# A change to a kernel

A Trainium2 kernel in Tile. Each change is traced through the code before it is run; then its result is given, and at the end why.

## The inputs

From the reference program:

~~~python
D_MODEL = 1024
BATCH = 1
SEQ = 256
DEPTH = 1
GRID_W = 64
CTX_LEN = 256
EPS = 1e-6
POS_BASE = 10000.0
N_MOD = 6
GLA_HEADS = 4
GLA_DK = 64
GLA_DV = 128
GLA_RANK = 16
GLA_GATE_NORM = 16.0
GLA_CHUNK = 64
GLA_QK_W = GLA_HEADS * GLA_DK
GLA_V_W = GLA_HEADS * GLA_DV
HY_WIDTH = D_MODEL - GLA_V_W
HY_ORDER = 2
HY_BANDS = 16
HY_EMB = 2 * HY_BANDS + 1
HY_HIDDEN = 64
HY_SHORT = 3
HY_MIN_DECAY = math.log(1e-2) / 1.5
HY_MAX_DECAY = math.log(1e-2) / 0.3
HY_FILTER_SCALE = 0.02
PROJ_SPLITS = (GLA_QK_W, 2 * GLA_QK_W, 2 * GLA_QK_W + GLA_V_W, 2 * GLA_QK_W + 2 * GLA_V_W,
               2 * GLA_QK_W + 2 * GLA_V_W + GLA_RANK, 2 * GLA_QK_W + 2 * GLA_V_W + 2 * GLA_RANK)
D_IN = 2 * GLA_QK_W + 2 * GLA_V_W + 2 * GLA_RANK + (HY_ORDER + 1) * HY_WIDTH
N_EXPERTS = 16
EC_FACTOR = 2
D_EXPERT = 1024
DEPTH_2 = 2
HEAD_DIM = 64
H_A = D_MODEL // HEAD_DIM
KV_A = 4
G_A = H_A // KV_A
WINDOW_A = 128
BLOCK_A = 128
H_B = D_MODEL // HEAD_DIM
BLOCK_B = 64
RMS_EPS = 1e-6
def setup_inputs(seed=0):
    out = dict(first_inputs(seed))
    for name, value in second_inputs(seed + 1).items():
        if name != "x":
            out[name + "_2"] = value
    return out
def setup_inputs(seed=0):
    import zlib
    import numpy as np
    out = dict(_drawn_inputs(seed))
    spreads = {}
    factors = {'ctx': 3.085,
     'c_ctx': 4.282,
     'norm_mix_g': 4.944,
     'gla_ba_f': 6.787,
     'gla_ba_b': 7.648,
     'gla_norm_g': 8.0,
     'hy_conv_b': 3.664,
     'hy_freq': 8.0,
     'norm_ffn_g': 8.0,
     'norm_mix_2': 3.883,
     'norm_ffn_2': 3.092,
     'norm_final_2': 19.099,
     'sink_a_2': 64.0}
    for name, (base, spread) in spreads.items():
        noise = np.random.default_rng([zlib.crc32(name.encode()), seed]).standard_normal(out[name].shape)
        drawn = base * np.exp(spread * noise) if base else spread * noise
        out[name] = jnp.asarray(drawn.astype(out[name].dtype))
    for name, factor in factors.items():
        out[name] = (out[name] * factor).astype(out[name].dtype)
    return out
~~~

## The kernel

This version passes the check below. Parts that the changes do not touch are left out, as marked.

~~~python
import math
from contextlib import ExitStack
import numpy as np
import concourse.bass as bass
import concourse.tile as tile
from concourse import mybir
F32 = mybir.dt.float32
F32R = mybir.dt.float32r
U32 = mybir.dt.uint32
AF = mybir.ActivationFunctionType
ALU = mybir.AluOpType
AX = mybir.AxisListType
PSUM = bass.MemoryType.PSUM
T = 256
D = 1024
# ... lines 16 to 22 left out
    return np.ascontiguousarray(np.asarray(a), dtype=np.float32)
# ... lines 24 to 57 left out
def _tables():
    f = np.float32
    t = {}
    rows = T // 64
    r = np.repeat(np.arange(rows, dtype=f), 64)
    col = np.tile(np.arange(64, dtype=f), rows)
# ... lines 64 to 75 stand in the diff
    z = np.concatenate([tl, np.cos(fb * w), -np.sin(fb * w)], axis=-1)
    t["z"] = z.T
    deltas = np.abs(np.linspace(math.log(1e-2) / 1.5, math.log(1e-2) / 0.3, 512, dtype=f))
    t["decay"] = np.exp(-tl * deltas).reshape(2, 128, 512).transpose(1, 0, 2).reshape(128, -1)
# ... lines 80 to 82 left out
    bf = (same & (s <= u)) * 1.0
    bb = (same & (s >= u)) * 1.0
# ... lines 85 to 90 left out
    gt = ((s2 > u2) * 1.0).reshape(2, 128, 256).transpose(1, 0, 2).reshape(128, -1)
    lt = ((s2 < u2) * 1.0).reshape(2, 128, 256).transpose(1, 0, 2).reshape(128, -1)
    t["gla"] = np.concatenate([bf - ref_f, bf, bb - ref_b, bb, gf, gb, gt, lt], axis=1) / 16
    ident = np.eye(128)
    rsum = np.zeros((128, 32))
    for q in range(4):
# ... lines 97 to 103 stand in the diff
    da = np.where(dist <= 128, dist, far)
    d1 = np.where(dist <= 64, dist, far)
    d2 = np.where((dist % 4 == 0) & (dist <= 256), dist, far)
    d3 = np.where((dist % 16 == 0) & (dist <= 1024), dist, far)
    A, B = [], []
    for tt in range(2):
        rr = slice(tt * 128, tt * 128 + 128)
        A.append(da[rr])
        B.append(np.concatenate([d1[rr], d2[rr, rr], d3[rr, rr]], axis=1))
    t["dist"] = np.concatenate(A + B, axis=1)
    return {k: np.ascontiguousarray(v, dtype=f) for k, v in t.items()}
def layout(i):
# ... lines 116 to 118 left out
    at = 0
# ... lines 120 to 143 left out
    a["wout"] = _f(_chunks(_tiles(i["w_out"][0])))
# ... lines 145 to 159 left out
    gu, dn = [], []
    for l in range(2):
        g, u = i["w_gate_2"][l], i["w_up_2"][l]
        gu.append(_chunks(_tiles(np.stack([g.reshape(1024, NF, 128), u.reshape(1024, NF, 128)], axis=2).reshape(1024, -1))))
        dn.append(_chunks(_tiles(i["w_down_2"][l])))
    a["gu"] = _f(np.concatenate(gu))
    a["dn"] = _f(np.concatenate(dn))
    return a
def unlayout(o):
# ... lines 169 to 174 stand in the diff
        self.sent = []
    def ahead(self, upto):
        while len(self.sent) < min(upto, len(self.chunks)):
            src = self.chunks[len(self.sent)]
            t = self.alloc("w")
            self.nc.sync.dma_start(t[:, : src.shape[1]], src)
            self.sent.append(t)
    def get(self, n):
        self.ahead(n + self.look)
        return self.sent[n]
def build(tc, I, out, debug=None):
    with ExitStack() as es:
        _build(es, tc, tc.nc, I, out, debug or {})
def _build(es, tc, nc, I, out, debug):
    cp = es.enter_context(tc.tile_pool(name="cp", bufs=1))
# ... lines 190 to 195 left out
    V, S, G, P = nc.vector, nc.scalar, nc.gpsimd, nc.tensor
    def ps():
        return pp.tile([128, 512], F32, tag="ps", name="ps")
    def big(name, dt=F32, shape=(128, 2048)):
        return bp.tile(list(shape), dt, tag="big", name=name)
    def mid(name, dt=F32, shape=(128, 1024)):
        return sp.tile(list(shape), dt, tag="mid", name=name)
    def hlf(name, dt=F32, shape=(128, 512)):
        return kp.tile(list(shape), dt, tag="half", name=name)
    def sml(name, dt=F32, shape=(128, 256)):
        return tp.tile(list(shape), dt, tag="sml", name=name)
    def few(name, n):
        return mp.tile([128, n], F32, tag="few%d" % n, name=name)
    def r(ap):
        return ap.bitcast(F32)
# ... lines 211 to 213 left out
    order = []
    where = {}
    def add(name, arr, lo, hi):
# ... lines 217 to 225 stand in the diff
    add("qkva", I["qkva"], 0, 6)
    add("outa", I["outa"], 0, 4)
    add("gu0", I["gu"], 0, NF)
    add("dn0", I["dn"], 0, 11)
    for j in range(8):
        add("qkb%d" % j, I["qkb"], 3 * j, 3 * j + 3)
# ... lines 232 to 234 left out
    add("dn1", I["dn"], 11, 22)
    st = Stream(nc, big, order, 4)
    def load(t, name, src=None):
        nc.sync.dma_start(t, I[name] if src is None else src)
        return t
# ... lines 240 to 270 stand in the diff
    V.memset(eps, EPS)
    modx = cp.tile([128, 48], F32, name="modx")
    modc = cp.tile([128, 16], F32, name="modc")
    def rsqrt(dst, src, scale):
        S.activation(dst, src, AF.Ln, bias=eps, scale=scale)
        S.activation(dst, dst, AF.Exp, scale=-0.5)
        return dst
    def total(ssum):
        p = ps()
        P.matmul(p[:, :T], ones, ssum, start=True, stop=True)
        return p[:, :T]
# ... lines 282 to 296 stand in the diff
        P.matmul(o, a[1], b[0], start=False, stop=stop)
    def tilew(parts, i):
        hi, lo = parts[i // 8]
        j = (i % 8) * 128
        return hi[:, j:j + 128], lo[:, j:j + 128]
    def hk(hs, k, a=0, b=T):
        return hs[k // 4][:, k % 4, 0, a:b], hs[k // 4][:, k % 4, 1, a:b]
    def hs_tiles(name, n=8):
        return [big("%s%d" % (name, i), F32R, (128, 4, 2, T)) for i in range(-(-n // 4))]
    sc = cp.tile([128, 8, 32], F32, name="sc")
# ... lines 307 to 335 stand in the diff
        rs = rsqrt(sml("rs"), total(ss), 1.0 / D)
# ... lines 337 to 344 stand in the diff
        hs = hs_tiles(name)
        for k in range(0, 8, 2):
            h = hlf("h", F32, (128, 2, T))
            for q in range(2):
                E.tensor_scalar(h[:, q], xn[:, T * (k + q):T * (k + q) + T], ge[:, k + q:k + q + 1],
                                mod[:, k + q:k + q + 1], ALU.mult, ALU.add)
# ... lines 351 to 427 stand in the diff
        for k in range(8):
            hi, lo = w[k // 4]
# ... lines 430 to 449 stand in the diff
                    hi, lo = w[kk // 2]
# ... lines 451 to 459 stand in the diff
        p = ps()
        for d in range(2):
            sts = range(tt, 2) if d == 0 else range(0, tt + 1)
            for q in sts:
                P.matmul(p[:, 256 * d:256 * d + 256], gl(d, q, tt), la["c"][:, q, 256 * d:256 * d + 256],
                         start=(q == sts[0]), stop=(q == sts[-1]))
# ... lines 466 to 472 stand in the diff
            hi, lo = w[k // 4]
# ... lines 474 to 489 stand in the diff
        for m in range(2):
            P.transpose(p[:, 128 * m:128 * m + 128], kT[:, m, 128 * tt:128 * tt + 128], ident)
        ktd = sml("ktd")
# ... lines 493 to 506 left out
        for v, src in ((2, kT), (0, qT)):
# ... lines 508 to 534 left out
        for tt in range(2):
# ... lines 536 to 554 left out
    def scores(d):
        mk = maskf if d == 0 else maskb
        for hp in range(2):
            p = ps()
            rr = slice(64 * hp, 64 * hp + 64)
            for tt in range(2):
                for h2 in range(2):
                    o = 256 * tt + 128 * h2
                    cc = slice(128 * tt, 128 * tt + 128)
                    P.matmul(p[:, o:o + 128], E[d][rr, h2, 2, cc], E[d][rr, h2, 0, cc], start=True, stop=True)
# ... lines 565 to 573 stand in the diff
        state_step(m // 2)
    G.tensor_add(scm[0], scm[0], scm[1])
    state_step(2)
    to_tc(0)
# ... lines 578 to 584 stand in the diff
                hi, lo = w[kk // 2]
# ... lines 586 to 592 stand in the diff
        for h in range(4):
            P.matmul(po[tt][:, 128 * h:128 * h + 128], scm[0][:, tt, h, :], vx[:, tt, 128 * h:128 * h + 128],
# ... lines 595 to 600 left out
                             sst[:, n if d == 0 else 3 - n, d, h // 2, :], start=False, stop=(h == 3 and d == 1))
        for h in range(4):
# ... lines 603 to 608 stand in the diff
            V.scalar_tensor_tensor(gs[:, tt, cs], po[tt][:, cs], r8[:, 4 * tt + h:4 * tt + h + 1], gs[:, tt, cs],
                                   ALU.mult, ALU.mult)
    yT = [big("yT%d" % i, F32R, (128, 4, 2, T)) for i in range(2)]
    for h in range(4):
        p = ps()
        for tt in range(2):
# ... lines 615 to 617 left out
    def spectrum(src, o, half):
        cs = slice(256 * half, 256 * half + 256)
        pu = [ps(), ps()]
        for z in range(2):
            for ft in range(2):
                for tt in range(2):
                    P.matmul(pu[z][:, 256 * ft:256 * ft + 256], dft[:, z, tt, 128 * ft:128 * ft + 128],
                             src[:, tt, cs], start=(tt == 0), stop=(tt == 1))
        kr, ks = spec[o][:, 0, :, cs], spec[o][:, 1, :, cs]
        ur, us = (q.rearrange("p (a b) -> p a b", a=2) for q in pu)
        y = mid("Y", F32, (128, 2, 2, 256))
        for z, (a, b, op) in enumerate(((kr, ks, ALU.subtract), (ks, kr, ALU.add))):
            t = hlf("Yt", F32, (128, 2, 256))
            V.tensor_mul(y[:, z], ur, a)
            V.tensor_mul(t, us, b)
# ... lines 633 to 645 stand in the diff
    for half in range(2):
        p = ps()
# ... lines 648 to 709 stand in the diff
    V.reciprocal(den, den)
    for tt in range(2):
        V.tensor_scalar(aff[:, tt, :], aff[:, tt, :], den[:, tt:tt + 1], None, ALU.mult)
    p = ps()
    for tt in range(2):
# ... lines 715 to 720 stand in the diff
        V.match_replace(wk, m8, wk, -1.0)
    V.tensor_scalar(wk, wk, 0.0, None, ALU.is_lt)
    p = ps()
    for tt in range(2):
        P.transpose(p[:, 16 * tt:16 * tt + 16], wk[:, 128 * tt:128 * tt + 128], ident[:16, :16])
    mt = cp.tile([128, 2, 16], F32, name="mt")
    V.tensor_copy(mt.rearrange("p a b -> p (a b)"), p[:, :32])
    p = ps()
    for tt in range(2):
        for q in range(tt + 1):
# ... lines 731 to 749 stand in the diff
        for tt in range(2):
# ... lines 751 to 757 stand in the diff
            self.g, self.pre = g, pre
            self.hs = hs_tiles("hs")
            self.acc = {}
        def add(self, name, sq):
            if name in self.acc:
                a = sml("ssq")
                G.tensor_add(a, self.acc[name], sq)
                sq = a
            self.acc[name] = sq
        def put(self, k, xk):
            hi, lo = hk(self.hs, k)
# ... lines 769 to 777 left out
        def finish(self, cols):
            shapes = [("row", sml("rs"), T)] + ([("col", few("rc", 2), 2)] if cols else [])
            self.r1 = {}
            for kind, dst, n in shapes:
# ... lines 782 to 791 left out
                if self.pre is not None:
# ... lines 793 to 799 left out
                    dst = dst2
# ... lines 801 to 809 left out
    for e in range(NEXP):
        pwT = sml("pwT")
        p = ps()
        for tt in range(2):
# ... lines 814 to 818 left out
        gu = ps()
# ... lines 820 to 836 left out
        for n in range(4):
            w = st.get(where["down%d" % e] + n)
            for kk in range(2):
                k = 2 * n + kk
                q = k % 4
                for dh in range(2):
                    P.matmul(y2[dh][32 * q:32 * q + 32, :], hT[:, k % 2, 32 * (k // 2):32 * (k // 2) + 32],
                             w[:, 1024 * kk + 512 * dh:1024 * kk + 512 * dh + 512], start=(k < 4), stop=(k >= 4))
        ye = mid("ye", F32, (128, 2, 512))
        S.copy(ye[:, 0], y2[0])
# ... lines 847 to 852 stand in the diff
            P.matmul(p[:, :T], ye[:, m // 4, 128 * (m % 4):128 * (m % 4) + 128], pwT, start=True, stop=True)
            V.scalar_tensor_tensor(acc[:, m, :], p[:, :T], modx[:, 40 + m:41 + m], acc[:, m, :], ALU.mult, ALU.add)
            if feed is not None:
                feed.put(m, acc[:, m, :])
    dump("x2", acc)
    dist = big("dist", F32, (128, 512 + 1024))
    load(dist, "dist")
    feed.finish(True)
    for k in range(8):
        V.scalar_tensor_tensor(x[:, k, :], x[:, k, :], vcol("gfin", k), feed.r1["row"], ALU.mult, ALU.mult)
    dump("xb2", x)
# ... lines 864 to 875 stand in the diff
        for ks in (range(0, late), range(late, nk)):
            while step is not None and live and ks.start == late:
                step()
            for o, first in items:
                for k in ks:
                    mm3(o, tw(first + k), hk(hs, k), k == 0, k == nk - 1)
# ... lines 882 to 888 stand in the diff
            o = [ps()[:, :T] for _ in range(n)]
            group(tw, hs, [(o[i], (m + i) * nk) for i in range(n)], nk, late if m == 0 else None, step)
            for i in range(n):
                xk = x[:, m + i, :]
                if scale is None:
                    V.tensor_add(xk, xk, o[i])
                else:
                    t = sml("t")
                    V.tensor_mul(t, o[i], scale)
                    V.tensor_add(xk, xk, t)
                if feed is not None:
                    feed.put(m + i, xk)
            m += n
# ... lines 902 to 908 stand in the diff
            if f == 0:
                feed.finish(False)
            sg = sml("sg")
            V.tensor_mul(sg, pg_, feed.row)
            S.activation(sg, sg, AF.Silu)
# ... lines 914 to 922 left out
    def attend(j, heads, W, score, values, ao, sink, wait):
        neg, den = few("neg", 4), few("dn4", 4)
        prob = big("prob", F32, (128, 4, 512))
        for tt in range(2):
# ... lines 927 to 945 left out
        for _ in range(wait):
# ... lines 947 to 949 left out
        for hl in range(2):
# ... lines 951 to 962 left out
        for _ in zip(*gens):
            pass
        hi, lo = hk(ao, j)
        S.copy(hi, o[:, :T])
        V.tensor_sub(lo, o[:, :T], r(hi))
        done.append(j)
        yield
    def step():
        for g in list(live):
            if next(g, "end") == "end":
# ... lines 973 to 984 stand in the diff
        for k in range(8):
            hi, lo = w[k // 4]
            c = (k % 4) * 256
            mm3(p[:, :256], hk(hs, k, 128 * tt, 128 * tt + 128), (hi[:, c:c + 256], lo[:, c:c + 256]), k == 0, k == 7)
        S.mul(vA[:, tt, :], p[:, :256], feed.col[:, tt:tt + 1])
# ... lines 990 to 1009 left out
    nxt = Feed(lambda k: vcol("gf0", k))
# ... lines 1011 to 1013 left out
    nxt = Feed(lambda k: vcol("gm1", k))
# ... lines 1015 to 1017 left out
    hs = feed.hs
    ao = hs_tiles("ao")
    done.clear()
    def attend_b(j, qk, vb):
        def score(p, hl, tt):
            rr = slice(64 * hl, 64 * hl + 64)
            tw = slice(128 * tt, 128 * tt + 128)
# ... lines 1025 to 1027 left out
        def values(oo, hl, pT):
# ... lines 1029 to 1031 left out
            for g in (1, 2):
                for tt in range(2):
                    P.matmul(oo[:, 128 * tt:128 * tt + 128], vb[:, tt, 128 * g + 64 * hl:128 * g + 64 * hl + 64],
                             pT[:, 1, 256 * (g - 1) + 128 * tt:256 * (g - 1) + 128 * tt + 128],
                             start=False, stop=(g == 2 and tt == 1))
                    yield
# ... lines 1038 to 1044 stand in the diff
            if j == 0 and m == 0:
                feed.finish(True)
            V.tensor_mul(qk[:, m, :], p, feed.row)
            step()
# ... lines 1049 to 1064 stand in the diff
        live.append(attend_b(j, qk, vb))
    nxt = Feed(lambda k: vcol("gf1", k))
    project("outb", ao, 8, nxt, None, step, len(done))
    dump("xB", x)
    feed = nxt
    nxt = Feed(lambda k: vcol("gfin2", k))
# ... lines 1071 to 1092 left out
~~~

## The check

Each version is built for the chip and then run in the instruction-level simulator with its race detector on. The run must end, and the outputs must be finite and agree with the reference within bounds. A version can fail by a data race, a semaphore race, a deadlock, NaN or inf, wrong values, a read of memory that it has not written, or a refusal by the build. The simulator fills memory that was never written with NaN and refuses most reads of bytes that still belong to an earlier tile. Tile gives a tile its slot at its first write; tiles of one tag take their slots in the order in which the code first writes them, while other ready work may be reordered; a deadlock over slots is found when the kernel is built.

## Change 1, to the kernel above

~~~diff
--- before.py
+++ after.py
@@ -64,12 +64,13 @@
     omega = (1.0 / (f(10000.0) ** (np.arange(256, dtype=f) / f(256)))).astype(f)
     er, ec = r[:, None] * omega, col[:, None] * omega
     pos = np.concatenate([np.sin(er), np.cos(er), np.sin(ec), np.cos(ec)], axis=-1).astype(f)
-    t["pos"] = pos.T.reshape(8, 128, T).transpose(1, 0, 2).reshape(128, -1)
+    pt = pos.T.reshape(8, 128, 4, 64).transpose(1, 0, 2, 3)
+    t["pos"] = np.concatenate([pt[:, :4, :, 0].reshape(128, -1), pt[:, 4:, 0, :].reshape(128, -1)], axis=1)
     n = np.arange(256, dtype=np.float64)
     ang = 2 * np.pi * ((n[:, None] * n[None, :]) % 511) / 511
-    wgt = np.where(n == 0, 1.0, 2.0)[:, None] / 511
-    mats = [np.cos(ang), np.sin(ang), wgt * np.cos(ang), wgt * np.sin(ang)]
+    mats = [np.cos(ang), np.sin(ang)]
     t["dft"] = np.stack([m.reshape(2, 128, 256) for m in mats]).transpose(2, 0, 1, 3).reshape(128, -1)
+    wgt = (np.where(n == 0, 1.0, 2.0) / 511).reshape(2, 128).T
     tl = np.linspace(0.0, 1.0, T, dtype=f)[:, None]
     w = (f(2.0 * math.pi) * np.arange(T, dtype=f)[:, None] / f(T)).astype(f)
     fb = np.linspace(1e-4, 15, 16, dtype=f)[None, :]
@@ -97,7 +98,7 @@
         rsum[32 * q + np.arange(32), np.arange(32)] = 1.0
     iota = np.broadcast_to(np.arange(32)[None, :] / 16.0, (128, 32))
     t["misc"] = np.concatenate(
-        [ident, bf, bb, rsum, iota], axis=1)
+        [ident, bf, bb, rsum, iota, wgt], axis=1)
     tok = (4 * np.arange(64)[None, :] + np.arange(4)[:, None]).reshape(-1)
     dist = np.abs(tok[:, None] - tok[None, :]).astype(np.float64)
     far = 1e30
@@ -169,6 +170,7 @@
     o = np.asarray(o).reshape(128, 8, 4, 64)
     return np.ascontiguousarray(o.transpose(3, 2, 1, 0).reshape(1, T, D))
 LOOK1, LOOK2, LOOK3 = 8, 13, 4
+LNEXP = "natural_log_exp_and_others"
 class Stream:
     def __init__(self, nc, alloc, chunks, look):
         self.nc, self.alloc, self.chunks, self.look = nc, alloc, chunks, look
@@ -217,9 +219,12 @@
         where[name] = len(order)
         order.extend(arr[n] for n in range(lo, hi))
     add("ada0", I["ada"], 0, 8)
-    add("win", I["win"], 0, 12)
-    add("ada1", I["ada"], 8, 24)
+    add("win", I["win"], 0, 8)
+    add("ada4", I["ada"], 8, 10)
+    add("win8", I["win"], 8, 12)
+    add("ada5", I["ada"], 10, 20)
     add("wout", I["wout"], 0, 4)
+    add("ada10", I["ada"], 20, 24)
     for e in range(NEXP):
         for n in ("gate", "up", "down"):
             add("%s%d" % (n, e), I["e_" + n], 4 * e, 4 * e + 4)
@@ -240,31 +245,32 @@
     vec = load(cp.tile([128, I["vec"].shape[1]], F32, name="vec"), "vec")
     wa33 = load(mid("wa33", F32, (33, 512 + 256 + 64)), "wa33")
     w2 = load(sml("w2", F32, (64, 64)), "w64", I["w64"][:, :64])
-    st.ahead(1)
-    xT = big("xT", F32, (128, 8, T))
-    xf = load(xT.rearrange("p a b -> p (a b)"), "xT")
-    pos = load(big("pos"), "pos")
-    st.ahead(3)
+    misc = load(cp.tile([128, 450], F32, name="misc"), "misc")
     w3 = load(big("w3", F32, (64, 2048)), "w64", I["w64"][:, 64:])
     dec = mid("dec", F32, (128, 2, 512))
     load(dec.rearrange("p a b -> p (a b)"), "decay")
     hyb = load(mid("hyb", F32, (1, 1024)), "hybias")
-    misc = load(cp.tile([128, 448], F32, name="misc"), "misc")
+    st.ahead(2)
+    xT = big("xT", F32, (128, 8, T))
+    xf = load(xT.rearrange("p a b -> p (a b)"), "xT")
+    pos = load(hlf("pos", F32, (128, 16 + 256)), "pos")
     st.ahead(4)
-    cx = load(big("cx"), "ctxT")
-    dft = big("dft", F32, (128, 4, 2, 256))
+    dft = mid("dft", F32, (128, 2, 2, 256))
     load(dft.rearrange("p a b c -> p (a b c)"), "dft")
-    wain = cp.tile([128, 8, 32], F32, name="wain")
-    load(wain.rearrange("p a b -> p (a b)"), "wa_in")
-    gla = load(big("gla", F32, (128, 6 * 128 + 1024)), "gla")
-    wrt = cp.tile([128, 8, 16], F32, name="wrt")
-    load(wrt.rearrange("p a b -> p (a b)"), "router")
+    def late_loads():
+        cx = load(big("cx"), "ctxT")
+        wain = hlf("wain", F32, (128, 8, 32))
+        load(wain.rearrange("p a b -> p (a b)"), "wa_in")
+        gla = load(big("gla", F32, (128, 6 * 128 + 1024)), "gla")
+        wrt = cp.tile([128, 8, 16], F32, name="wrt")
+        load(wrt.rearrange("p a b -> p (a b)"), "router")
+        return cx, wain, gla, wrt
     def vcol(name, k=0, n=1):
         a = VEC[name][0] + k
         return vec[:, a:a + n]
     ident = misc[:, 0:128]
     maskf, maskb = misc[:, 128:256], misc[:, 256:384]
-    rsum, iota = misc[:, 384:416], misc[:, 416:448]
+    rsum, iota, wgt = misc[:, 384:416], misc[:, 416:448], misc[:, 448:450]
     ones = cp.tile([128, 128], F32, name="ones")
     V.memset(ones, 1.0)
     eps = cp.tile([128, 1], F32, name="eps")
@@ -282,15 +288,23 @@
     def split(dst, src):
         S.copy(dst[0], src)
         V.tensor_sub(dst[1], src, r(dst[0]))
-    def wsplit(n, size=2048):
-        w = st.get(n)
-        res = []
-        for a in range(0, size, 1024):
-            b = min(a + 1024, size)
-            hl = big("whl", F32R, (128, 2, 1024))
-            split((hl[:, 0, :b - a], hl[:, 1, :b - a]), w[:, a:b])
-            res.append((hl[:, 0], hl[:, 1]))
-        return res
+    split_parts = {}
+    def pre(n):
+        if n not in split_parts:
+            w = st.get(n)
+            size = order[n].shape[1]
+            split_parts[n] = []
+            step = 1024 if size == 2048 else size // 2
+            for a in range(0, size, step):
+                b = a + step
+                hl = big("whl", F32R, (128, 2, 1024))
+                split((hl[:, 0, :b - a], hl[:, 1, :b - a]), w[:, a:b])
+                split_parts[n].append((hl[:, 0], hl[:, 1]))
+    def wsplit(n, nxt=None):
+        pre(n)
+        if nxt is not None:
+            pre(nxt)
+        return split_parts.pop(n)
     def mm3(o, a, b, start, stop):
         P.matmul(o, a[0], b[0], start=start, stop=False)
         P.matmul(o, a[0], b[1], start=False, stop=False)
@@ -307,29 +321,78 @@
     V.memset(sc, 0.0)
     S.activation(sc[:, :, 0:1], vcol("c", 0, 8).unsqueeze(2), AF.Silu)
     S.activation(sc[:, :, 1:2], vcol("cctx", 0, 8).unsqueeze(2), AF.Silu)
-    def ada(first, n0, n1):
-        pm = ps()
-        for n in range(n0, n1):
-            pa = ps()
-            for kh in range(2):
-                w = st.get(where[first] + 2 * n + kh)
-                for kk in range(4):
-                    P.matmul(pa[32 * kk:32 * kk + 32, :], sc[:, 4 * kh + kk, :], w[:, 512 * kk:512 * kk + 512],
-                             start=(kh == 0), stop=(kh == 1))
-            sa = hlf("sa")
-            S.copy(sa, pa)
-            for cb in range(4):
-                j = 4 * (n - n0) + cb
-                P.matmul(pm[:, 2 * j:2 * j + 2], sa[:, 128 * cb:128 * cb + 128], rsum[:, 0:2], start=True, stop=True)
-        m = 4 * (n1 - n0)
-        v = pm[:, :2 * m].rearrange("p (a b) -> p a b", b=2)
-        V.tensor_add(modx[:, 4 * n0:4 * n1].unsqueeze(2), v[:, :, 0:1], vcol("bada", 4 * n0, m).unsqueeze(2))
-        if n0 == 0:
-            V.tensor_add(modc.unsqueeze(2), v[:, :, 1:2], vcol("bada", 0, 16).unsqueeze(2))
-    where["ada1"] -= 8
-    ada("ada0", 0, 4)
-    V.tensor_add(xf, xf, pos)
-    def xnorm(src, dst, name):
+    def ada(n, first):
+        pa, pm = ps(), ps()
+        for kh in range(2):
+            w = st.get(first + kh)
+            for kk in range(4):
+                P.matmul(pa[32 * kk:32 * kk + 32, :], sc[:, 4 * kh + kk, :], w[:, 512 * kk:512 * kk + 512],
+                         start=(kh == 0), stop=(kh == 1))
+        sa = hlf("sa")
+        S.copy(sa, pa)
+        for cb in range(4):
+            P.matmul(pm[:, 2 * cb:2 * cb + 2], sa[:, 128 * cb:128 * cb + 128], rsum[:, 0:2], start=True, stop=True)
+        v = pm[:, :8].rearrange("p (a b) -> p a b", b=2)
+        V.tensor_add(modx[:, 4 * n:4 * n + 4].unsqueeze(2), v[:, :, 0:1], vcol("bada", 4 * n, 4).unsqueeze(2))
+        if n < 4:
+            V.tensor_add(modc[:, 4 * n:4 * n + 4].unsqueeze(2), v[:, :, 1:2], vcol("bada", 4 * n, 4).unsqueeze(2))
+    fb = cp.tile([64, 2], F32, name="fb")
+    V.tensor_mul(fb[:, 0:1], vcol("freq")[:64], vcol("b1")[:64])
+    V.tensor_mul(fb[:, 1:2], vcol("freq")[:64], vcol("b2")[:64])
+    MAGIC = 1.5 * 2.0 ** 23
+    TWO_PI = 2 * math.pi
+    c1 = 6.28125
+    c2 = float(np.float32(np.round((TWO_PI - c1) * 2 ** 21) / 2 ** 21))
+    c3 = TWO_PI - c1 - c2
+    hd = None
+    for layer in range(2):
+        p = ps()
+        if layer == 0:
+            P.matmul(p[:64, :T], wa33[:, 768:832], wa33[:, 512:768], start=True, stop=True)
+        else:
+            P.matmul(p[:64, :T], w2, hd, start=True, stop=True)
+        ar = sml("ar", F32, (64, T))
+        V.tensor_scalar(ar, p[:64, :T], vcol("freq")[:64], fb[:, layer:layer + 1], ALU.mult, ALU.add)
+        kk = sml("kk", F32, (64, T))
+        V.tensor_scalar(kk, ar, 1.0 / TWO_PI, MAGIC, ALU.mult, ALU.add)
+        V.tensor_scalar(kk, kk, MAGIC, None, ALU.subtract)
+        for cc in (c1, c2, c3):
+            V.scalar_tensor_tensor(ar, kk, -cc, ar, ALU.mult, ALU.add)
+        V.tensor_scalar(ar, ar, 3.1415925, -3.1415925, ALU.min, ALU.max)
+        hd = sml("hd", F32, (64, T))
+        last_sin = S.activation(hd, ar, AF.Sin)
+    with tc.issue_after(last_sin.ins):
+        S.preload_act_table_set(LNEXP)
+    filt = [big("filt%d" % i, F32, (128, 4, 512)) for i in range(2)]
+    def taps(o):
+        for q in (2 * o, 2 * o + 1):
+            for tt in range(2):
+                p = ps()
+                P.matmul(p, hd[:, 128 * tt:128 * tt + 128], w3[:, 512 * q:512 * q + 512], start=True, stop=True)
+                V.tensor_mul(filt[tt][:, q, :], p, dec[:, tt, :])
+        V.tensor_add(filt[0][0:1, 2 * o, :], filt[0][0:1, 2 * o, :], hyb[:, 512 * o:512 * o + 512])
+        V.memset(filt[0][0:1, 2 * o + 1, :], 0.0)
+        hsum = big("hsum", F32, (128, 2, 2, 512))
+        for tt in range(2):
+            V.tensor_add(hsum[:, 0, tt, :], filt[tt][:, 2 * o, :], filt[tt][:, 2 * o + 1, :])
+            G.tensor_sub(hsum[:, 1, tt, :], filt[tt][:, 2 * o, :], filt[tt][:, 2 * o + 1, :])
+        return hsum
+    spec = [big("spec%d" % o, F32, (128, 2, 2, 512)) for o in range(2)]
+    def spectra(o, hsum):
+        for z in range(2):
+            for ft in range(2):
+                p = ps()
+                for tt in range(2):
+                    P.matmul(p, dft[:, z, tt, 128 * ft:128 * ft + 128], hsum[:, z, tt, :], start=(tt == 0), stop=(tt == 1))
+                S.mul(spec[o][:, z, ft, :], p, wgt[:, ft:ft + 1])
+    hs0 = taps(0)
+    ada(0, where["ada0"])
+    V.tensor_add(xT[:, 0:4].rearrange("p k (r c) -> p (k r) c", r=4), xT[:, 0:4].rearrange("p k (r c) -> p (k r) c", r=4),
+                 pos[:, 0:16, None].to_broadcast([128, 16, 64]))
+    for k in range(4, 8):
+        V.tensor_add(xT[:, k].rearrange("p (r c) -> p r c", r=4), xT[:, k].rearrange("p (r c) -> p r c", r=4),
+                     pos[:, None, 16 + 64 * (k - 4):16 + 64 * (k - 3)].to_broadcast([128, 4, 64]))
+    def xnorm(src, dst):
         S.activation(dst, src, AF.Square)
         ss = sml("ss")
         V.tensor_reduce(ss, dst.rearrange("p (k t) -> p t k", k=8), AX.X, ALU.add)
@@ -337,8 +400,6 @@
         V.tensor_mul(dst.rearrange("p (k t) -> p k t", k=8), src.rearrange("p (k t) -> p k t", k=8),
                      rs[:, None, :].to_broadcast([128, 8, T]))
         return dst
-    xn = xnorm(xf, pos, "x")
-    cn = xnorm(cx, big("cn"), "c")
     def modulated(xn, mod, name, E):
         ge = few("ge", 8)
         V.scalar_tensor_tensor(ge, mod[:, 8:16], 1.0, vcol("gmix", 0, 8), ALU.add, ALU.mult)
@@ -351,77 +412,55 @@
             d = hs[k // 4][:, k % 4:k % 4 + 2]
             split((d[:, :, 0], d[:, :, 1]), h)
         return hs
-    hc = modulated(cn, modc, "hc", G)
+    ada(1, where["ada0"] + 2)
+    xn = xnorm(xf, big("xn"))
+    spectra(0, hs0)
+    hs1 = taps(1)
+    ada(2, where["ada0"] + 4)
+    cx, wain, gla, wrt = late_loads()
+    spectra(1, hs1)
+    ada(3, where["ada0"] + 6)
     hx = modulated(xn, modx, "hx", V)
-    fb = cp.tile([64, 2], F32, name="fb")
-    V.tensor_mul(fb[:, 0:1], vcol("freq")[:64], vcol("b1")[:64])
-    V.tensor_mul(fb[:, 1:2], vcol("freq")[:64], vcol("b2")[:64])
-    MAGIC = 1.5 * 2.0 ** 23
-    TWO_PI = 2 * math.pi
-    c1 = 6.28125
-    c2 = float(np.float32(np.round((TWO_PI - c1) * 2 ** 21) / 2 ** 21))
-    c3 = TWO_PI - c1 - c2
-    hd = None
-    for layer in range(2):
-        p = ps()
-        if layer == 0:
-            P.matmul(p[:64, :T], wa33[:, 768:832], wa33[:, 512:768], start=True, stop=True)
-        else:
-            P.matmul(p[:64, :T], w2, hd, start=True, stop=True)
-        ar = sml("ar", F32, (64, T))
-        V.tensor_scalar(ar, p[:64, :T], vcol("freq")[:64], fb[:, layer:layer + 1], ALU.mult, ALU.add)
-        kk = sml("kk", F32, (64, T))
-        V.tensor_scalar(kk, ar, 1.0 / TWO_PI, None, ALU.mult)
-        V.tensor_scalar(kk, kk, MAGIC, None, ALU.add)
-        V.tensor_scalar(kk, kk, MAGIC, None, ALU.subtract)
-        for cc in (c1, c2, c3):
-            V.scalar_tensor_tensor(ar, kk, -cc, ar, ALU.mult, ALU.add)
-        V.tensor_scalar(ar, ar, 3.1415925, -3.1415925, ALU.min, ALU.max)
-        hd = sml("hd", F32, (64, T))
-        S.activation(hd, ar, AF.Sin)
-    filt = [big("filt%d" % i, F32, (128, 4, 512)) for i in range(2)]
-    for q in range(4):
+    wah = [hlf("wah%d" % z, F32R, (128, 8 * 32 + 96)) for z in range(2)]
+    for z in range(2):
+        V.memset(wah[z][:, 256:].bitcast(F32), 0.0)
+    split([t[:, :256] for t in wah], wain.rearrange("p a b -> p (a b)"))
+    lacx = big("la", F32, (128, 2, 2, 512))
+    la = {"c": lacx[:, 0], "x": lacx[:, 1]}
+    def gates(n, hs):
+        p = ps()
+        for k in range(8):
+            mm3(p[:, :T], (wah[0][:, 32 * k:32 * k + 128], wah[1][:, 32 * k:32 * k + 128]), hk(hs, k), k == 0, k == 7)
+        aT = sml("aT", F32, (33, T))
+        V.memset(aT[32:33, :], 1.0)
+        V.tensor_copy(aT[0:32, :], p[0:32, :T])
+        yield
         for tt in range(2):
             p = ps()
-            P.matmul(p, hd[:, 128 * tt:128 * tt + 128], w3[:, 512 * q:512 * q + 512], start=True, stop=True)
-            V.tensor_mul(filt[tt][:, q, :], p, dec[:, tt, :])
-    spec = [big("spec%d" % o, F32, (128, 2, 2, 512)) for o in range(2)]
-    for o in range(2):
-        V.tensor_add(filt[0][0:1, 2 * o, :], filt[0][0:1, 2 * o, :], hyb[:, 512 * o:512 * o + 512])
-        V.memset(filt[0][0:1, 2 * o + 1, :], 0.0)
-        hsum = big("hsum", F32, (128, 2, 2, 512))
-        for tt in range(2):
-            G.tensor_add(hsum[:, 0, tt, :], filt[tt][:, 2 * o, :], filt[tt][:, 2 * o + 1, :])
-            G.tensor_sub(hsum[:, 1, tt, :], filt[tt][:, 2 * o, :], filt[tt][:, 2 * o + 1, :])
-        for z in range(2):
-            for ft in range(2):
-                p = ps()
-                for tt in range(2):
-                    P.matmul(p, dft[:, z, tt, 128 * ft:128 * ft + 128], hsum[:, z, tt, :], start=(tt == 0), stop=(tt == 1))
-                S.copy(spec[o][:, z, ft, :], p)
-    wah = big("wah", F32R, (128, 2, 8, 128))
-    G.memset(wah.bitcast(F32), 0.0)
-    split((wah[:, 0, :, 0:32], wah[:, 1, :, 0:32]), wain)
-    aT = {}
-    for n, hs in (("c", hc), ("x", hx)):
-        p = ps()
-        for k in range(8):
-            mm3(p[:, :T], (wah[:, 0, k, :], wah[:, 1, k, :]), hk(hs, k), k == 0, k == 7)
-        aT[n] = sml("aT", F32, (33, T))
-        V.memset(aT[n][32:33, :], 1.0)
-        V.tensor_copy(aT[n][0:32, :], p[0:32, :T])
-    lacx = big("la", F32, (128, 2, 2, 512))
-    la = {"c": lacx[:, 0], "x": lacx[:, 1]}
-    for n in ("c", "x"):
-        for tt in range(2):
-            p = ps()
-            P.matmul(p, aT[n][:, 128 * tt:128 * tt + 128], wa33[:, 0:512], start=True, stop=True)
+            P.matmul(p, aT[:, 128 * tt:128 * tt + 128], wa33[:, 0:512], start=True, stop=True)
             l = hlf("l")
             S.activation(l, p, AF.Abs)
             S.activation(l, l, AF.Exp, scale=-1.0)
             S.activation(l, l, AF.Ln, bias=1.0)
             V.scalar_tensor_tensor(la[n][:, tt, :], p, 0.0, l, ALU.min, ALU.subtract)
-    w = wsplit(where["win"])
+        yield
+    gx = gates("x", hx)
+    next(gx)
+    pre(where["win"])
+    cn = xnorm(cx, big("cn"))
+    hc = modulated(cn, modc, "hc", G)
+    next(gx)
+    w = wsplit(where["win"], where["win"] + 1)
+    kT = hlf("kT", F32, (128, 2, T))
+    for m in range(2):
+        p = ps()
+        for k in range(8):
+            hi, lo = w[k // 4]
+            j = (k % 4) * 256 + 128 * m
+            mm3(p[:, :T], (hi[:, j:j + 128], lo[:, j:j + 128]), hk(hx, k), k == 0, k == 7)
+        S.copy(kT[:, m, :], p[:, :T])
+    gc = gates("c", hc)
+    next(gc)
     kc = hlf("kc", F32, (128, 2, T))
     for tt in range(2):
         p = ps()
@@ -430,20 +469,23 @@
             j = (k % 4) * 256
             mm3(p[:, :256], hk(hc, k, 128 * tt, 128 * tt + 128), (hi[:, j:j + 256], lo[:, j:j + 256]), k == 0, k == 7)
         V.tensor_copy(kc[:, tt, :], p[:, :256])
-    kT = hlf("kT", F32, (128, 2, T))
-    for m in range(2):
-        p = ps()
-        for k in range(8):
-            hi, lo = w[k // 4]
-            j = (k % 4) * 256 + 128 * m
-            mm3(p[:, :T], (hi[:, j:j + 128], lo[:, j:j + 128]), hk(hx, k), k == 0, k == 7)
-        S.copy(kT[:, m, :], p[:, :T])
+    next(gc)
+    E = [big("E%d" % d, F32, (128, 2, 3, T)) for d in range(2)]
+    def decays(d):
+        for dt in range(2):
+            for tt in range(2):
+                p = ps()
+                P.matmul(p[:, :256], la["x"][:, tt, 256 * d + 128 * dt:256 * d + 128 * dt + 128],
+                         gla[:, 256 * d:256 * d + 256], start=True, stop=True)
+                ts_ = slice(128 * tt, 128 * tt + 128)
+                S.activation(E[d][:, dt, 0:2, ts_], p[:, :256].rearrange("p (a b) -> p a b", a=2), AF.Exp)
+                S.activation(E[d][:, dt, 2, ts_], p[:, :128], AF.Exp, scale=-1.0)
     vc = mid("vc", F32, (128, 2, 512))
     vx = mid("vx", F32, (128, 2, 512))
     pv = [ps() for _ in range(4)]
     for n in range(2):
-        w = wsplit(where["win"] + 1 + n)
-        for i, hs in enumerate((hc, hx)):
+        w = wsplit(where["win"] + 1 + n, where["win"] + 2 + n)
+        for i, hs in enumerate((hx, hc)):
             for tt in range(2):
                 for kk in range(4):
                     k = 4 * n + kk
@@ -451,9 +493,10 @@
                     j = (kk % 2) * 512
                     mm3(pv[2 * i + tt], hk(hs, k, 128 * tt, 128 * tt + 128), (hi[:, j:j + 512], lo[:, j:j + 512]),
                         k == 0, k == 7)
-    for tt in range(2):
-        S.copy(vc[:, tt, :], pv[tt])
-        V.tensor_copy(vx[:, tt, :], pv[2 + tt])
+        decays(n)
+    for tt in range(2):
+        S.copy(vx[:, tt, :], pv[tt])
+        V.tensor_copy(vc[:, tt, :], pv[2 + tt])
     gl = lambda d, q, tt: gla[:, 768 + 512 * d + 256 * q + 128 * tt:768 + 512 * d + 256 * q + 128 * tt + 128]
     ec = mid("ec", F32, (128, 2, 2, T))
     for tt in range(2):
@@ -466,7 +509,7 @@
         S.activation(ec[:, tt].rearrange("p a b -> p (a b)"), p, AF.Exp)
         G.tensor_mul(ec[:, tt], ec[:, tt], kc[:, tt, None, :].to_broadcast([128, 2, 256]))
     qT = hlf("qT", F32, (128, 2, T))
-    w = wsplit(where["win"] + 3)
+    w = wsplit(where["win"] + 3, where["win"] + 4)
     for m in range(2):
         p = ps()
         for k in range(8):
@@ -474,16 +517,6 @@
             j = (k % 4) * 256 + 128 * m
             mm3(p[:, :T], (hi[:, j:j + 128], lo[:, j:j + 128]), hk(hx, k), k == 0, k == 7)
         S.mul(qT[:, m, :], p[:, :T], 0.125)
-    E = [big("E%d" % d, F32, (128, 2, 3, T)) for d in range(2)]
-    for d in range(2):
-        for dt in range(2):
-            for tt in range(2):
-                p = ps()
-                P.matmul(p[:, :256], la["x"][:, tt, 256 * d + 128 * dt:256 * d + 128 * dt + 128],
-                         gla[:, 256 * d:256 * d + 256], start=True, stop=True)
-                ts_ = slice(128 * tt, 128 * tt + 128)
-                S.activation(E[d][:, dt, 0:2, ts_], p[:, :256].rearrange("p (a b) -> p a b", a=2), AF.Exp)
-                S.activation(E[d][:, dt, 2, ts_], p[:, :128], AF.Exp, scale=-1.0)
     ke = mid("ke", F32, (128, 2, 2, T))
     for tt in range(2):
         p = ps()
@@ -565,9 +598,8 @@
             V.copy_predicated(scm[d].rearrange("p a (b c) s -> p (a b) c s", c=2)[:, :, hp, :],
                               mk.bitcast(U32)[:, None, :].to_broadcast([128, 4, 128]),
                               p.rearrange("p (a b) -> p a b", b=128))
-    hy0 = where["win"] + 4
     for m in range(0, 4, 2):
-        w = wsplit(hy0 + m // 2)
+        w = wsplit(where["win"] + 4 + m // 2, where["win"] + 5 + m // 2)
         hy_proj(m, w)
         hy_proj(m + 1, w)
         scores(m // 2)
@@ -578,7 +610,7 @@
     gs = mid("gs", F32, (128, 2, 512))
     pg = [ps(), ps()]
     for n in range(2):
-        w = wsplit(where["win"] + 6 + n)
+        w = wsplit(where["win"] + 6 + n, where["win"] + 7 if n == 0 else None)
         for tt in range(2):
             for kk in range(4):
                 k = 4 * n + kk
@@ -586,7 +618,9 @@
                 j = (kk % 2) * 512
                 mm3(pg[tt], hk(hx, k, 128 * tt, 128 * tt + 128), (hi[:, j:j + 512], lo[:, j:j + 512]), k == 0, k == 7)
     for tt in range(2):
-        S.activation(gs[:, tt, :], pg[tt], AF.Silu)
+        last_silu = S.activation(gs[:, tt, :], pg[tt], AF.Silu)
+    with tc.issue_after(last_silu.ins):
+        S.preload_act_table_set(LNEXP)
     ss8, r8 = few("ss8", 8), few("r8", 8)
     po = [ps(), ps()]
     for tt in range(2):
@@ -603,6 +637,8 @@
             jk = sml("jk", F32, (128, 128))
             S.activation(jk, po[tt][:, 128 * h:128 * h + 128], AF.Square, accum_out=ss8[:, 4 * tt + h:4 * tt + h + 1])
     rsqrt(r8, ss8, 1.0 / 128)
+    ada(4, where["ada4"])
+    pre(where["win8"])
     for tt in range(2):
         for h in range(4):
             cs = slice(128 * h, 128 * h + 128)
@@ -633,13 +669,13 @@
             G.tensor_tensor(y[:, z], y[:, z], t, op)
         return y
     for m in range(4, 8, 2):
-        w = wsplit(hy0 + 2 + m // 2)
+        w = wsplit(where["win8"] + (m - 4) // 2, where["win8"] + (m - 2) // 2)
         hy_proj(m, w)
         hy_proj(m + 1, w)
     to_tc(1)
     ys = [spectrum(tct[:, 0], 0, half) for half in range(2)]
     for m in range(8, 12, 2):
-        w = wsplit(hy0 + 2 + m // 2)
+        w = wsplit(where["win8"] + (m - 4) // 2, where["win8"] + 3)
         hy_proj(m, w)
         hy_proj(m + 1, w)
     zt = mid("zt", F32, (128, 2, 512))
@@ -648,62 +684,80 @@
         for tt in range(2):
             for ft in range(2):
                 for z in range(2):
-                    P.matmul(p[:, 256 * tt:256 * tt + 256], dft[:, 2 + z, ft, 128 * tt:128 * tt + 128], ys[half][:, z, ft, :],
+                    P.matmul(p[:, 256 * tt:256 * tt + 256], dft[:, z, ft, 128 * tt:128 * tt + 128], ys[half][:, z, ft, :],
                              start=(ft == 0 and z == 0), stop=(ft == 1 and z == 1))
         cs = slice(256 * half, 256 * half + 256)
         V.tensor_mul(zt[:, :, cs], p.rearrange("p (a b) -> p a b", a=2), tct[:, 1, :, cs])
-    ada("ada1", 4, 6)
-    ys = [spectrum(zt, 1, half) for half in range(2)]
-    ada("ada1", 6, 10)
+        ada(5 + half, where["ada5"] + 2 * half)
+    ys = []
+    for half in range(2):
+        ys.append(spectrum(zt, 1, half))
+        ada(7 + half, where["ada5"] + 4 + 2 * half)
+    st.look = LOOK1
+    pre(where["wout"])
+    pre(where["wout"] + 1)
     for half in range(2):
         for cc in range(2):
             c = 2 * half + cc
             p = ps()
             for ft in range(2):
                 for z in range(2):
-                    P.matmul(p[:, :T], ys[half][:, z, ft, 128 * cc:128 * cc + 128], dft[:, 2 + z, ft, :],
+                    P.matmul(p[:, :T], ys[half][:, z, ft, 128 * cc:128 * cc + 128], dft[:, z, ft, :],
                              start=(ft == 0 and z == 0), stop=(ft == 1 and z == 1))
             yh = sml("yh")
             V.tensor_mul(yh, p[:, :T], u[2][:, c, :])
             split((yT[1][:, c, 0], yT[1][:, c, 1]), yh)
-    ada("ada1", 10, 12)
-    st.look = LOOK1
+    ge = few("ge", 8)
+    V.scalar_tensor_tensor(ge, modx[:, 32:40], 1.0, vcol("gffn", 0, 8), ALU.add, ALU.mult)
+    xg = big("xg", F32, (128, 8, T))
+    pt = [[ps() for q in range(2)] for tt in range(2)]
+    ht = [big("ht%d" % i, F32R, (128, 2, 1024)) for i in range(2)]
     sumsq = None
-    for m0 in range(0, 8, 4):
-        ws = [wsplit(where["wout"] + m0 // 2 + i) for i in range(2)]
-        pm = [ps() for _ in range(4)]
-        for kh in range(2):
-            for q in range(4):
-                for k in range(4 * kh, 4 * kh + 4):
-                    mm3(pm[q][:, :T], tilew(ws[q // 2], 8 * (q % 2) + k), hk(yT, k), k == 0, k == 7)
-        for q in range(4):
+    pm = {}
+    def wout_part(m0, kh):
+        ws = [wsplit(where["wout"] + m0 // 2)]
+        for q in range(2):
             m = m0 + q
-            V.scalar_tensor_tensor(xT[:, m, :], pm[q][:, :T], modx[:, 16 + m:17 + m], xT[:, m, :], ALU.mult, ALU.add)
+            if m not in pm:
+                pm[m] = ps()
+            for k in range(8):
+                mm3(pm[m][:, :T], tilew(ws[0], 8 * q + k), hk(yT, k), k == 0, k == 7)
+    for m0 in range(0, 8, 2):
+        if m0 < 4:
+            pre(where["wout"] + m0 // 2 + 2)
+        wout_part(m0, 0)
+        for m in (m0, m0 + 1):
+            V.scalar_tensor_tensor(xT[:, m, :], pm[m][:, :T], modx[:, 16 + m:17 + m], xT[:, m, :], ALU.mult, ALU.add)
             sq = sml("sq")
             S.activation(sq, xT[:, m, :], AF.Square)
+            S.mul(xg[:, m, :], xT[:, m, :], ge[:, m:m + 1])
             if sumsq is None:
                 sumsq = sq
             else:
                 a = sml("ssq")
                 V.tensor_add(a, sumsq, sq)
                 sumsq = a
+            for tt in range(2):
+                P.transpose(pt[tt][m // 4][:, 128 * (m % 4):128 * (m % 4) + 128], xg[:, m, 128 * tt:128 * tt + 128], ident)
+        pm.clear()
     dump("x1", xT)
-    rs = rsqrt(sml("rs"), total(sumsq), 1.0 / D)
-    ge = few("ge", 8)
-    V.scalar_tensor_tensor(ge, modx[:, 32:40], 1.0, vcol("gffn", 0, 8), ALU.add, ALU.mult)
-    hn = big("hn", F32, (128, 8, T))
+    p = ps()
+    for tt in range(2):
+        P.matmul(p[:, tt:tt + 1], sumsq[:, 128 * tt:128 * tt + 128], ones[:, 0:1], start=True, stop=True)
+    rc = rsqrt(few("rc1", 2), p[:, :2], 1.0 / D)
+    pl = ps()
+    for tt in range(2):
+        for k in range(8):
+            P.matmul(pl[:, 16 * tt:16 * tt + 16], xg[:, k, 128 * tt:128 * tt + 128], wrt[:, k, :], start=(k == 0), stop=(k == 7))
     for k in range(8):
-        V.scalar_tensor_tensor(hn[:, k, :], xT[:, k, :], ge[:, k:k + 1], rs, ALU.mult, ALU.mult)
-        S.activation(hn[:, k, :], hn[:, k, :], AF.Identity, bias=modx[:, 24 + k:25 + k])
-    acc = big("acc", F32, (128, 8, T))
-    G.tensor_copy(acc.rearrange("p k (r i) -> p k r i", r=4), xT.rearrange("p k (i r) -> p k r i", r=4))
-    p = ps()
-    for tt in range(2):
-        for k in range(8):
-            P.matmul(p[:, 16 * tt:16 * tt + 16], hn[:, k, 128 * tt:128 * tt + 128], wrt[:, k, :], start=(k == 0), stop=(k == 7))
+        P.matmul(pl[:, 32:48], modx[:, 24 + k:25 + k].to_broadcast([128, 128]), wrt[:, k, :], start=(k == 0), stop=(k == 7))
+    lsh = cp.tile([128, 16], F32, name="lsh")
+    V.tensor_copy(lsh, pl[:, 32:48])
+    lg = cp.tile([128, 2, 16], F32, name="lg")
+    for tt in range(2):
+        V.scalar_tensor_tensor(lg[:, tt], pl[:, 16 * tt:16 * tt + 16], rc[:, tt:tt + 1], lsh, ALU.mult, ALU.add)
     aff = cp.tile([128, 2, 16], F32, name="aff")
     mx, den = few("mx", 2), few("den", 2)
-    lg = p[:, :32].rearrange("p (a b) -> p a b", a=2)
     V.tensor_reduce(mx, lg, AX.X, ALU.max, negate=True)
     for tt in range(2):
         S.activation(aff[:, tt, :], lg[:, tt, :], AF.Exp, bias=mx[:, tt:tt + 1], accum_out=den[:, tt:tt + 1])
@@ -715,6 +769,13 @@
         P.transpose(p[:16, 128 * tt:128 * tt + 128], aff[:, tt, :], ident)
     wk = sml("wk", F32, (16, T))
     V.tensor_copy(wk, p[:16, :T])
+    for tt in range(2):
+        for q in range(2):
+            cs = slice(512 * q, 512 * q + 512)
+            S.mul(ht[0][:, tt, cs], pt[tt][q], rc[:, tt:tt + 1])
+    ada(9, where["ada5"] + 8)
+    ada(10, where["ada10"])
+    ada(11, where["ada10"] + 2)
     m8 = cp.tile([16, 8], F32, name="m8")
     for _ in range(4):
         V.max(m8, wk)
@@ -731,19 +792,18 @@
             P.matmul(p[:, 16 * tt:16 * tt + 16], gl(1, q, tt), mt[:, q, :], start=(q == 0), stop=(q == tt))
     key = cp.tile([128, 2, 16], F32, name="key")
     V.tensor_scalar(key, mt, -1000.0, 1000.0, ALU.mult, ALU.add)
+    for tt in range(2):
+        for q in range(2):
+            cs = slice(512 * q, 512 * q + 512)
+            V.scalar_tensor_tensor(ht[1][:, tt, cs], pt[tt][q], rc[:, tt:tt + 1], r(ht[0][:, tt, cs]), ALU.mult, ALU.subtract)
     kf = key.rearrange("p a b -> p (a b)")
     V.tensor_add(kf, kf, p[:, :32])
     hot = mid("hot", F32R, (128, 2, 16, 32))
     for tt in range(2):
         V.tensor_tensor(hot[:, tt], key[:, tt, :, None].to_broadcast([128, 16, 32]),
                         iota[:, None, :].to_broadcast([128, 16, 32]), ALU.is_equal)
-    ht = [big("ht%d" % i, F32R, (128, 2, 1024)) for i in range(2)]
-    for tt in range(2):
-        for q in range(2):
-            p = ps()
-            for k in range(4):
-                P.transpose(p[:, 128 * k:128 * k + 128], hn[:, 4 * q + k, 128 * tt:128 * tt + 128], ident)
-            split((ht[0][:, tt, 512 * q:512 * q + 512], ht[1][:, tt, 512 * q:512 * q + 512]), p)
+    acc = big("acc", F32, (128, 8, T))
+    G.tensor_copy(acc.rearrange("p k (r i) -> p k r i", r=4), xT.rearrange("p k (i r) -> p k r i", r=4))
     xs = [big("xs%d" % i, F32, (128, 4, 512)) for i in range(2)]
     for k in range(8):
         p = ps()
@@ -751,7 +811,10 @@
             for z in range(2):
                 P.matmul(p, ht[z][:, tt, 128 * k:128 * k + 128], hot[:, tt].rearrange("p a b -> p (a b)"),
                          start=(tt == 0 and z == 0), stop=(tt == 1 and z == 1))
-        (V.tensor_copy if k % 2 else S.copy)(xs[k // 4][:, k % 4, :], p)
+        if k % 2:
+            V.tensor_scalar(xs[k // 4][:, k % 4, :], p, modx[:, 24 + k:25 + k], None, ALU.add)
+        else:
+            S.activation(xs[k // 4][:, k % 4, :], p, AF.Identity, bias=modx[:, 24 + k:25 + k])
     st.look = LOOK2
     class Feed:
         def __init__(self, g, pre=None):
@@ -847,6 +910,7 @@
         V.tensor_copy(ye[:, 1], y2[1])
         if e == NEXP - 1:
             st.look = LOOK3
+            pre(where["qkva"])
             feed = Feed(lambda k: gpre[:, k:k + 1], lambda k: vcol("gfin", k))
         for m in range(8):
             p = ps()
@@ -864,12 +928,13 @@
     live = []
     done = []
     class Tiles:
-        def __init__(self, name):
-            self.at, self.parts = where[name], {}
+        def __init__(self, name, n):
+            self.at, self.n, self.parts = where[name], n, {}
         def __call__(self, i):
             c = i // 16
             if c not in self.parts:
-                self.parts[c] = wsplit(self.at + c)
+                nxt = self.at + c + 1
+                self.parts[c] = wsplit(self.at + c, nxt if nxt < len(order) and order[nxt].shape[1] else None)
             return tilew(self.parts[c], i % 16)
     def group(tw, hs, items, nk=8, late=None, step=None):
         late = nk if late is None else late
@@ -882,7 +947,7 @@
                 if step is not None:
                     step()
     def project(name, hs, nk, feed, scale, step=None, late=None, lead=3):
-        tw = Tiles(name)
+        tw = Tiles(name, 0)
         m = 0
         while m < 8:
             n = min(lead, 8 - m)
@@ -902,7 +967,7 @@
             lead = 1
     def ffn(l, feed, nxt):
         hid = hs_tiles("hid", NF)
-        tw = Tiles("gu%d" % l)
+        tw = Tiles("gu%d" % l, 0)
         for f in range(NF):
             pg_, pu_ = ps()[:, :T], ps()[:, :T]
             group(tw, feed.hs, [(pg_, 16 * f), (pu_, 16 * f + 8)], 8, 7 if f == 0 else None)
@@ -973,12 +1038,12 @@
                 live.remove(g)
     hs = feed.hs
     kA = mid("kA", F32, (128, 2, T))
-    tw = Tiles("qkva")
+    tw = Tiles("qkva", 0)
     o = [ps()[:, :T] for _ in range(2)]
     group(tw, hs, [(o[m], 8 * m) for m in range(2)], 8, 7)
     for m in range(2):
         V.tensor_mul(kA[:, m, :], o[m], feed.row)
-    w = wsplit(where["qkva"] + 1)
+    w = wsplit(where["qkva"] + 1, where["qkva"] + 2)
     vA = mid("vA", F32, (128, 2, 256))
     for tt in range(2):
         p = ps()
@@ -1038,7 +1103,7 @@
         return attend(j, (2 * j, 2 * j + 1), 512, score, values, ao, False, 2)
     for j in range(8):
         qk = big("qk", F32, (128, 6, T))
-        tw = Tiles("qkb%d" % j)
+        tw = Tiles("qkb%d" % j, 0)
         for m in range(6):
             p = ps()[:, :T]
             group(tw, hs, [(p, 8 * m)], 8)
@@ -1049,16 +1114,15 @@
         vb = mid("vb", F32, (128, 2, 384))
         pv = [ps(), ps()]
         for n in range(2):
-            w = st.get(where["vb%d" % j] + n)
+            c = where["vb%d" % j] + n
+            w = wsplit(c, c + 1)
             for kk in range(4):
-                if kk % 2 == 0:
-                    hl = big("whl", F32R, (128, 2, 1024))
-                    hi, lo = hl[:, 0], hl[:, 1]
-                    split((hi[:, :768], lo[:, :768]), w[:, 384 * kk:384 * kk + 768])
                 k = 4 * n + kk
-                c = 384 * (kk % 2)
+                hi, lo = w[kk // 2]
+                o = 384 * (kk % 2)
                 for tt in range(2):
-                    mm3(pv[tt][:, :384], hk(hs, k, 128 * tt, 128 * tt + 128), (hi[:, c:c + 384], lo[:, c:c + 384]), k == 0, k == 7)
+                    mm3(pv[tt][:, :384], hk(hs, k, 128 * tt, 128 * tt + 128), (hi[:, o:o + 384], lo[:, o:o + 384]),
+                        k == 0, k == 7)
             step()
         for tt in range(2):
             S.mul(vb[:, tt, :], pv[tt][:, :384], feed.col[:, tt:tt + 1])
~~~

### Trace

1. The hunks in order:
- `_tables`: `pos` becomes 16 + 256 columns; `dft` loses its weighted pair; `wgt` joins `misc` as two more columns.
- Constants: `LNEXP` is added.
- Stream order: `win` is cut into 8 + 4 chunks; `ada` into `ada0` (n 0–3), `ada4`, `ada5` (n 5–9) and `ada10` (n 10–11).
- Loads: order and tags change (`pos`, `wain` to `half`, `dft` to `mid`); four loads go into `late_loads`.
- `wsplit` gains a cache filled by `pre`.
- `ada(n, first)` now writes four `modx` columns per call.
- The Hyena filter moves ahead of `xnorm`; `gates` and `decays` become functions; `wah` is packed at a 32-column pitch.
- GLA projections: order changes, and `preload_act_table_set` is called twice.
- Some of the `ada` calls are spread over the Hyena part.
- The `wout` loop makes `xg` and transposes it into four `pt` banks; router logits are built from `xg`, `rc` and `lsh`.
- `ht` is evacuated in two steps; the shift is added at `xs`.
- `Tiles` and the `vb` loop go through `wsplit`.

2. Tables. `misc` is 128 + 128 + 128 + 32 + 32 + 2 = 450 columns, as the tile is. `pos` is 4·4 + 4·64 = 272, equal to `16 + 256`; the first four blocks vary with the row and the last four with the column, and the two adds broadcast over the other axis. For `dft`, the weight depends on frequency, which is the partition of `spec`; `S.mul(spec[o][:, z, ft, :], p, wgt[:, ft:ft + 1])` scales there, and the inverse then uses plain cos and sin. The arithmetic is equivalent.

3. Does `wsplit` ever miss or repeat a chunk? `pre(n)` runs first, so the pop always finds its key. Win trips: `win`+0 pre-split, then +1, +2; n = 0 takes +1 and prepares +2, n = 1 takes +2 and prepares +3. Later m = 0 takes +4 and prepares +5, m = 2 takes +5 and prepares +6; +7 ends with `None`. For `win8`, m = 4, 6, 8, 10 take 0, 1, 2, 3; m = 10 asks for `nxt` 3, which `pre` already holds, so nothing repeats. A `vb` chunk of 1536 columns splits at step 768, matching `o = 384 * (kk % 2)`. The indexing holds.

4. `wah`: 8·32 + 96 = 352 columns; k = 7 reads 224 to 352, all written, by the memset of `256:` and by the split of `:256`. Rows 32–127 of the product are other heads' columns, and only `p[0:32, :T]` is copied. Nothing unwritten is taken.

5. The new `ada`. It writes `modx[:, 4 * n:4 * n + 4]` and, for n < 4, `modc`. The 48 columns of `modx` need n = 0 to 11. Call sites in program order:
- 0, 1, 2, 3 before `hx`, so columns 0–15. `modulated` uses 0–15, and `modc` 0–15 is complete too.
- `ada(4, where["ada4"])`: 16–19.
- `ada(5 + half, ...)`: 20–27.
- `ada(7 + half, ...)`: 28–35.
- `ada(9, ...)`, `ada(10, ...)`, `ada(11, ...)`: 36–47, placed after `V.tensor_copy(wk, p[:16, :T])`.

6. Who reads `modx` between those calls? The residual reads `modx[:, 16 + m:17 + m]`, at most column 23: written by n = 5. The shift reads `24 + k`, at most 31: written by n = 7. The FFN scale reads `V.scalar_tensor_tensor(ge, modx[:, 32:40], 1.0, ...)`, placed before the `wout` loop. Columns 32–35 come from n = 8. Columns 36–39 come only from n = 9, which stands after the whole `wout` loop and the softmax.

7. Does anything else fill columns 36–39 first? `modx = cp.tile([128, 48], F32, name="modx")` is followed by no memset in the printed lines; the memsets nearby are of `eps`, `ones` and `sc`. In the version before, `ada("ada1", 6, 10)` wrote columns 24–39 before this read, so the old order covered it. Could the scheduler move `ada(9)` ahead? Dependencies follow the traced order: the read comes first and the later write to the same columns is a write after a read, which has to be kept behind it. So the read finds bytes never written, on every schedule.

8. What follows? The simulator's NaN fill stands in these bytes; `ge` columns 4–7 depend on them, and through `S.mul(xg[:, m, :], xT[:, m, :], ge[:, m:m + 1])` for m = 4 to 7 so do the logits, `lg` and `ht`. The `cp` bytes of `modx` have their own name, so no earlier tile's data would stand there.

9. Remaining places. PSUM slots: `pt` holds four banks from m = 4 until the `ht[1]` step; `pm` (two), `p`, `pl` and each `ada` pair are released in turn, so with eight slots no cycle appears; the pool's own line is left out. Each transpose fills its own 128 columns, and the Trainium skill's PSUM page states that `first_mm` clears bits, not data, so the earlier quarters of a `pt` bank survive. The three `pl` groups run one after another in separate columns and none is resumed, so a later `start` harms no open sum.

10. Router algebra: (x·ge)·rc plus the shift times `wrt` equals the old logits, with `lsh` from a broadcast stationary operand of step 0. `xs` gains the shift after the one-hot product, when that is copied out of PSUM. No second fault is found there. The stream's `ada` chunks for n = 9 stay in `big` slots across the `wout` loop; the slot count is in left-out lines.

11. Forecast: the certain fault, on all schedules, is the read of `modx[:, 36:40]` by `ge` before `ada(9, where["ada5"] + 8)` writes it. It should be met as a read of memory never written; a report in terms of NaN is the nearest alternative.

Verdict before the run: it reads memory that it has not written, or goes out of bounds (chance of passing: 3 in 100).

### Result

The version read memory that it had not written, or went out of bounds.

~~~text
RuntimeError: Attempt to read data for sbuf tensor modx_108 (id: 22) accessed memory that's partially uninitialized
~~~

## Why change 1 failed

Another version passed the same check. Against the failing version:

~~~diff
--- before.py
+++ after.py
@@ -693,6 +693,7 @@
     for half in range(2):
         ys.append(spectrum(zt, 1, half))
         ada(7 + half, where["ada5"] + 4 + 2 * half)
+    ada(9, where["ada5"] + 8)
     st.look = LOOK1
     pre(where["wout"])
     pre(where["wout"] + 1)
@@ -773,7 +774,6 @@
         for q in range(2):
             cs = slice(512 * q, 512 * q + 512)
             S.mul(ht[0][:, tt, cs], pt[tt][q], rc[:, tt:tt + 1])
-    ada(9, where["ada5"] + 8)
     ada(10, where["ada10"])
     ada(11, where["ada10"] + 2)
     m8 = cp.tile([16, 8], F32, name="m8")
~~~

`V.scalar_tensor_tensor(ge, modx[:, 32:40], 1.0, vcol("gffn", 0, 8), ALU.add, ALU.mult)` reads `modx` columns 32 to 39. Each `ada(n, first)` now writes only `modx[:, 4 * n:4 * n + 4]`. Before this read the code calls n = 0 to 8, which fills columns 0 to 35. Columns 36 to 39 come from `ada(9, where["ada5"] + 8)`, traced after the softmax and the first `ht` evacuation. The printed lines give `modx` no memset, so half of the eight columns read hold nothing, which fits "partially uninitialized" on `modx_108`. The message names the tensor and no instruction; it is the `ge` read, since the other printed reads of `modx` before `ada(9, ...)` stay within written columns, and the repair below moves only the call that writes columns 36 to 39.

The deciding fact is the order in the code: a read traced before its write gets no wait on that write. In the old kernel `ada("ada1", 6, 10)` filled columns 24 to 39 before the read.

The repair adds `ada(9, where["ada5"] + 8)` after the loop over `ada(7 + half, ...)` and drops the late call. This cures the order rather than hiding it. By the code a chip would be harmed too: `ge` columns 4 to 7 would be built from whatever bytes lay there, and the router and `ht` would inherit them (not run).

The trace in hindsight. The forecast was right. Steps 5 to 7 decided it: step 5 lists the columns per call, step 6 sets the read of 32 to 39 against them, step 7 rules out another writer in the printed lines and a helpful reordering. The counts hold: nine calls of four columns reach 35, and `ada(9)` gives 36 to 39. A false step, without effect on the verdict: step 4 calls rows 32–127 of the `wah` product "other heads' columns"; `wah[z][:, 32 * k:32 * k + 128]` runs on into the weight columns of the next k-blocks, or into the zeros after 256, and only rows 0 to 31 are copied. Step 9's four `pt` banks from m = 4 is right; the `m // 4 == 0` pair is already held from m = 0. Step 9's "eight slots" rests on the left-out pool line, and step 10 on a left-out slot count. The result settles the doubt about an early writer of columns 36 to 39; no second fault was named.

To carry over. When one call that filled a wide range of a tile is split into calls filling narrow slices at scattered places, list for each reader the slices it spans and check that every one is written earlier in the code, above all a reader whose range straddles two calls.
